# A change to a kernel

A Trainium2 kernel in Tile for eight cores. Each change is traced through the code before it is run; then its result is given, and at the end why.

## The inputs

From the reference program:

~~~python
D_MODEL = 1024
BATCH = 1
SEQ = 512
DEPTH = 1
MEM_LEN = 256
CONV_WIDTH = 512
CONV_K = 3
HG_HEADS = 4
HG_F = 128
HG_I = 128
HG_QK = HG_HEADS * HG_F
HG_WIDTH = HG_HEADS * HG_I
HG_CHUNK = 32
MEM_HEADS = 4
MEM_HEAD_DIM = 128
MEM_WIDTH = MEM_HEADS * MEM_HEAD_DIM
N_BRANCH = 3
BRANCH_WIDTH = 512
D_FF = 4 * D_MODEL
ALPHA = (2.0 * DEPTH) ** 0.25
BETA = (8.0 * DEPTH) ** -0.25
LN_EPS = 1e-5
RMS_EPS = 1e-6
IN_SPLITS = (CONV_WIDTH, CONV_WIDTH, CONV_WIDTH, HG_QK, HG_QK, HG_WIDTH, HG_WIDTH, MEM_WIDTH, D_MODEL, D_MODEL, D_MODEL)
IN_COLS = sum(IN_SPLITS)
kernel_name = "hybrid_conv_hgrn2_memattn_postnorm"
_drawn_inputs = setup_float32
def setup_float32(seed: int = 0) -> dict:
    key = jax.random.key(0)
    ks = jax.random.split(key, 20)
    nrm = jax.random.normal
    f32 = jnp.float32
    return {
        'x': nrm(ks[0], (BATCH, SEQ, D_MODEL), f32),
        'mem': nrm(ks[1], (BATCH, MEM_LEN, D_MODEL), f32),
        'lower_bounds': 0.02 * nrm(ks[2], (DEPTH, HG_QK), f32),
        'w_in': nrm(ks[3], (DEPTH, D_MODEL, IN_COLS), f32) * D_MODEL ** -0.5,
        'conv_w': nrm(ks[4], (DEPTH, CONV_K, CONV_WIDTH), f32) * CONV_K ** -0.5,
        'hg_norm_w': 1.0 + 0.02 * nrm(ks[5], (DEPTH, HG_I), f32),
        'w_mem_k': nrm(ks[6], (DEPTH, D_MODEL, MEM_WIDTH), f32) * D_MODEL ** -0.5,
        'w_mem_v': nrm(ks[7], (DEPTH, D_MODEL, MEM_WIDTH), f32) * (D_MODEL ** -0.5 * BETA),
        'w_branch': nrm(ks[8], (DEPTH, N_BRANCH, BRANCH_WIDTH, D_MODEL), f32) * (BRANCH_WIDTH ** -0.5 * BETA),
        'b_gate': 0.02 * nrm(ks[9], (DEPTH, N_BRANCH * D_MODEL), f32),
        'w_o': nrm(ks[10], (DEPTH, D_MODEL, D_MODEL), f32) * (D_MODEL ** -0.5 * BETA),
        'ln1_g': 1.0 + 0.02 * nrm(ks[11], (DEPTH, D_MODEL), f32),
        'ln1_b': 0.02 * nrm(ks[12], (DEPTH, D_MODEL), f32),
        'w_up': nrm(ks[13], (DEPTH, D_MODEL, D_FF), f32) * (D_MODEL ** -0.5 * BETA),
        'w_down': nrm(ks[14], (DEPTH, D_FF, D_MODEL), f32) * (D_FF ** -0.5 * BETA),
        'ln2_g': 1.0 + 0.02 * nrm(ks[15], (DEPTH, D_MODEL), f32),
        'ln2_b': 0.02 * nrm(ks[16], (DEPTH, D_MODEL), f32),
    }
def setup_float32(seed=0):
    import zlib
    import numpy as np
    out = dict(_drawn_inputs(seed))
    spreads = {}
    factors = {'mem': 6.068,
     'hg_norm_w': 64.0,
     'w_mem_k': 6.932,
     'w_mem_v': 5.81,
     'b_gate': 8.0,
     'ln1_g': 7.595,
     'ln1_b': 7.854,
     'ln2_g': 8.165,
     'ln2_b': 8.173}
    for name, (base, spread) in spreads.items():
        noise = np.random.default_rng([zlib.crc32(name.encode()), seed]).standard_normal(out[name].shape)
        drawn = base * np.exp(spread * noise) if base else spread * noise
        out[name] = __import__('jax').numpy.asarray(drawn.astype(out[name].dtype))
    for name, factor in factors.items():
        out[name] = (out[name] * factor).astype(out[name].dtype)
    return out
def setup_inputs():
    return {k: jnp.asarray(v).astype(jnp.bfloat16) for k, v in setup_float32(0).items()}
~~~

## The kernel

This version passes the check below. Parts that the changes do not touch are left out, as marked.

~~~python
import concourse.bass as bass
import concourse.tile as tile
from concourse import mybir
from concourse.masks import make_identity
ALL = ("core_a", "core_b", "hbm")
ALPHA = 2.0 ** 0.25
LN_EPS = 1e-5
RMS_EPS = 1e-6
AF = mybir.ActivationFunctionType
OP = mybir.AluOpType
F32 = mybir.dt.float32
BF = mybir.dt.bfloat16
U16 = mybir.dt.uint16
AX = mybir.AxisListType
def input_shard_spec():
    return {
        "conv_w": (None, None, ALL),
        "w_mem_k": (None, None, ("core_a", "core_b")),
        "w_mem_v": (None, None, ("core_a", "core_b")),
        "w_branch": (None, None, None, ALL),
        "w_o": (None, None, ALL),
        "w_up": (None, None, ALL),
        "w_down": (None, ALL, None),
    }
def kernel(tc, ins, outs):
    nc = tc.nc
    PE, ACT, DVE, POOL, SP = nc.tensor, nc.scalar, nc.vector, nc.gpsimd, nc.sync
    ET = mybir.EngineType
# ... lines 29 to 32 left out
    with tc.sbuf_pool(name="sb", bufs=1) as sb, tc.sbuf_pool(name="tfp", bufs=12) as ctx_tf, \
# ... lines 34 to 36 left out
        def T(shape, dt, name):
            return sb.tile(shape, dt, name=name)
        def TF(shape, dt, name):
            return ctx_tf.tile(shape, dt, name="tf")
        def P(shape=(128, 512), dt=F32):
            return pp.tile(list(shape), dt, name="ps")
        ev_a = T([64, 8, 512], BF, "ev_a")
        ev_b = T([128, 8, 256], BF, "ev_b")
        ev_c = T([128, 8, 256], BF, "ev_c")
        ev_m = [T([128, 8, 256], BF, f"ev_m{h}") for h in range(2)]
        ev_z = [T([128, 8, 256], BF, f"ev_z{h}") for h in range(2)]
        ev_s = [T([128, 2, 256], BF, f"ev_s{h}") for h in range(2)]
        ev_p = [T([128, 1024], BF, f"ev_p{t}") for t in range(4)]
        ev_oo = [T([128, 8, 256], BF, f"ev_oo{i}") for i in range(2)]
        ev_o = [ev_oo[t // 2][64 * (t % 2):64 * (t % 2) + 64, :, :] for t in range(4)]
        recv = [ev_a[:], ev_b[:], ev_c[:]] + [e[:] for e in ev_m + ev_z] + [e[0:16, :, :] for e in ev_s] + [e[:] for e in ev_p] + ev_o
        x_sb = T([128, 4, 1024], BF, "x_sb")
        for t in range(4):
            (ACT if t % 2 else SP).dma_start(out=x_sb[:, t, :], in_=x[t * 128:(t + 1) * 128, :])
        ACT.preload_act_table_set("natural_log_exp_and_others")
        warm = T([128, 512], BF, "warm")
        DVE.memset(warm[:], 0.0)
        ident = T([128, 128], BF, "ident")
        make_identity(nc, ident[:])
        scanm = T([128, 512], BF, "scanm")
        POOL.memset(scanm[:], 1.0)
        POOL.memset(scanm[:].rearrange("p (n c) -> p n c", c=128)[:, :, 0:1], 0.0)
        KV = T([128, 2, 640], BF, "KV")
        POOL.memset(KV[:], 0.0)
        xT = T([128, 8, 512], BF, "xT")
        pidg = POOL.partition_id()
        nw_b = T([128, 1], BF, "nw_b")
        POOL.dma_start(out=nw_b[:], in_=ins["hg_norm_w"][0].rearrange("(p o) -> p o", o=1))
        cw_b = T([64, 3], BF, "cw_b")
        POOL.dma_start(out=cw_b[:], in_=ins["conv_w"][0].rearrange("t c -> c t"))
        bg_b = T([128, 3], BF, "bg_b")
        POOL.dma_start(out=bg_b[:], in_=ins["b_gate"][0].rearrange("(b c) -> c b", b=3)[bass.ds(pidg * 128, 128), :])
        cmask = T([128, 4, 32], BF, "cmask")
        POOL.memset(cmask[:], 1.0)
        POOL.affine_select(out=cmask[:], in_=cmask[:], pattern=[[32, 4], [1, 32]], compare_op=OP.is_ge,
                           fill=0.0, base=0, channel_multiplier=-1)
# ... lines 78 to 81 left out
        eps_r = T([128, 2], F32, "eps_r")
# ... lines 83 to 87 left out
        POOL.memset(Sall[:, 0, :], 0.0)
        for e in ev_s:
            POOL.memset(e[:], 0.0)
        with tc.collective(replica_groups=groups, shared_outs=recv, sems=len(recv)) as cc, \
                tc.manual_schedule(engines={ET.PE, ET.Activation, ET.DVE, ET.SP, ET.Pool}):
            sem = list(cc.sems)
            s_a, s_b, s_c = sem[0:3]
            s_m, s_z, s_s, s_p, s_o = sem[3:5], sem[5:7], sem[7:9], sem[9:13], sem[13:17]
            def bcast(dst, src, sem, **kw):
                dst = dst[tuple([slice(None)] * len(dst.shape))]
                inc = cc.remote_dma_broadcast_einops(dst, src, remote_sem=sem, **kw)
                cc.wait_inc(sem, inc, acquire=[dst])
            pid = SP.partition_id()
            hd = pid // 2
            vh = pid % 2
            pidv = DVE.partition_id()
            pidt = PE.partition_id()
            def wcol(name, pieces):
                n = sum(p[1] for p in pieces)
                w = T([128, 8, n], BF, name)
                c = 0
                for off, k in pieces:
                    SP.dma_start(out=w[:, :, c:c + k],
                                 in_=w_in[:, bass.ds(off, k)].rearrange("(k p) n -> p k n", p=128))
                    c += k
                return w
# ... lines 114 to 122 left out
            wv = T([128, 8, 128], BF, "wv")
            def wmem(w, nm):
                SP.dma_start(out=w[:], in_=ins[nm][0].rearrange("(p k) n -> p k n", k=8))
            wmq = wcol("wmq", [(hd * 128 + o_mq, 128)])
# ... lines 127 to 136 left out
            SP.dma_start(out=wc[:], in_=wbr[2].rearrange("(r p) c -> p r c", p=128))
            gb1 = T([128, 2, 8], BF, "gb1")
            SP.dma_start(out=gb1[:, 0, :], in_=ins["ln1_g"][0].rearrange("(k p) -> p k", p=128))
            SP.dma_start(out=gb1[:, 1, :], in_=ins["ln1_b"][0].rearrange("(k p) -> p k", p=128))
            wup = T([128, 8, 512], BF, "wup")
            wo = T([128, 8, 128], BF, "wo")
            wdn = T([128, 4, 1024], BF, "wdn")
            gbo = T([128, 2, 128], BF, "gbo")
            gb2r = T([4, 2, 256], BF, "gb2r")
            def late_loads(which):
                if which == 0:
                    DVE.memset(wo[0:1, 0, 0:1], 0.0)
                    SP.dma_start(out=wo[:], in_=ins["w_o"][0].rearrange("(r p) c -> p r c", p=128))
                    SP.dma_start(out=wup[:, 0:4, :], in_=ins["w_up"][0][0:512].rearrange("(r p) c -> p r c", p=128))
                elif which == 1:
                    DVE.memset(wup[0:1, 4, 0:1], 0.0)
                    SP.dma_start(out=wup[:, 4:8, :], in_=ins["w_up"][0][512:1024].rearrange("(r p) c -> p r c", p=128))
                else:
                    DVE.memset(gbo[0:1, 0, 0:1], 0.0)
                    for i, nm in enumerate(("g", "b")):
                        SP.dma_start(out=gbo[:, i, :], in_=ins["ln1_" + nm][0][bass.ds(pid * 128, 128)]
                                     .rearrange("(o d) -> o d", o=1).to_broadcast([128, 128]))
                        SP.dma_start(out=gb2r[:, i, :], in_=ins["ln2_" + nm][0].rearrange("(c d) -> c d", c=4))
                    SP.dma_start(out=wdn[:], in_=ins["w_down"][0].rearrange("(r p) c -> p r c", p=128))
            pw_ = P()
            for _ in range(6):
                PE.matmul(pw_[:], lhsT=warm[:, 0:128], rhs=warm[:], start=True, stop=True)
            for t in range(4):
                p = P((128, 1024), BF)
                for k in range(8):
                    PE.transpose(p[:, k * 128:(k + 1) * 128], x_sb[:, t, k * 128:(k + 1) * 128], ident[:])
                for kk in range(2):
                    o = xT[:, 4 * kk:4 * kk + 4, t * 128:(t + 1) * 128]
                    i_ = p[:, kk * 512:(kk + 1) * 512].rearrange("p (k t) -> p k t", k=4)
                    if kk:
                        ACT.copy(out=o, in_=i_)
                    else:
                        DVE.tensor_copy(out=o, in_=i_)
            own = bass.ds((pidt % 2) * 256, 256)
            ownv = bass.ds((pidv % 2) * 256, 256)
            def proj(w, m=128):
                p = P()
                for k in range(8):
                    PE.matmul(p[:m, :], lhsT=w[:, k, 0:m], rhs=xT[:, k, :], start=(k == 0), stop=(k == 7))
                return p
            def proj_own(w):
                p = P((128, 256))
                for k in range(8):
                    PE.matmul(p[:], lhsT=w[:, k, :], rhs=xT[:, k, own], start=(k == 0), stop=(k == 7))
                return p
            pf = proj(wf)
            fc = TF([128, 512], F32, "fc")
            DVE.tensor_scalar(out=fc[:], in0=pf[:], scalar1=-44.0, scalar2=None, op0=OP.max)
            ef = TF([128, 512], F32, "ef")
            ACT.activation(out=ef[:], in_=fc[:], func=AF.Exp, scale=-1.0)
            Lf = TF([128, 512], F32, "Lf")
            ACT.activation(out=Lf[:], in_=ef[:], func=AF.Ln, bias=1.0)
            cs = TF([128, 512], F32, "cs")
# ... lines 195 to 292 left out
            ca = TF([64, 512], F32, "ca")
            def tap(k):
                DVE.scalar_tensor_tensor(out=ca[:], in0=upad[:, k:k + 512], scalar=cw[:, k:k + 1], in1=ca[:],
                                         op0=OP.mult, op1=OP.add)
# ... lines 297 to 336 left out
            KT = T([128, 256], BF, "KT")
# ... lines 338 to 373 left out
            for t in range(2):
                DVE.tensor_scalar(out=pn[:, t, :], in0=pe[:, t, :], scalar1=sm[:, t:t + 1], scalar2=None, op0=OP.mult)
            DVE.tensor_copy(out=Vm[:], in_=pv_[:].rearrange("p (t d) -> p t d", t=2))
            def tok(h):
                return slice(256 * h, 256 * h + 256)
            gate = [T([128, 512], BF, f"gate{b}") for b in range(3)]
            pgt = {}
            def gates(b, h):
                pgt[b, h] = p = P((128, 256))
                for k in range(8):
                    PE.matmul(p[:], lhsT=wg[b][:, k, :], rhs=xT[:, k, tok(h)], start=(k == 0), stop=(k == 7))
                ACT.activation(out=gate[b][:, tok(h)], in_=p[:], func=AF.Sigmoid, bias=bg[:, b:b + 1])
            gates(0, 0)
            pT = P(dt=BF)
            for m in range(2):
                for t in range(2):
                    PE.transpose(pT[:, (m * 2 + t) * 128:(m * 2 + t + 1) * 128], pn[:, t, m * 128:(m + 1) * 128], ident[:])
            pnT = T([128, 2, 256], BF, "pnT")
            DVE.tensor_copy(out=pnT[:], in_=pT[:].rearrange("p (m t) -> p m t", m=2))
# ... lines 393 to 397 left out
            DVE.tensor_copy(out=yc[:], in_=pO[:])
            bcast(ev_c, yc[:], s_c, repeat="R p f -> S p R f")
            late_loads(0)
            gates(2, 0)
            gates(0, 1)
            gates(1, 1)
            gbL = T([128, 8, 128], BF, "gbL")
            POOL.memset(gbL[:], 0.0)
            sumR = T([128, 4, 64], BF, "sumR")
            POOL.memset(sumR[:], 0.0)
            e01 = T([128, 2, 128], BF, "e01")
            POOL.memset(e01[:], 0.0)
# ... lines 410 to 422 left out
            POOL.memset(pair[:], 1.0 / 1024)
            pvw = pair[:].rearrange("q (p c) -> q p c", c=4)
            POOL.affine_select(out=pvw, in_=pvw, pattern=[[-4, 32], [0, 4]], compare_op=OP.is_ge, fill=0.0, base=0,
                               channel_multiplier=1)
            POOL.affine_select(out=pvw, in_=pvw, pattern=[[4, 32], [0, 4]], compare_op=OP.is_ge, fill=0.0, base=3,
                               channel_multiplier=-1)
            DVE.tensor_copy(out=gbL[:, :, 0:1], in_=gb1[:, 0, :].unsqueeze(2))
            DVE.tensor_copy(out=gbL[:, :, 32:33], in_=gb1[:, 1, :].unsqueeze(2))
            g1o = T([128, 1], F32, "g1o")
            DVE.tensor_copy(out=g1o[:], in_=gb1[:, 0, bass.ds(pidv, 1)])
            for h in range(2):
                if h:
                    gates(2, 1)
                    ACT.preload_act_table_set("natural_log_exp_and_others")
                pc, pa, pb = P((128, 256)), P((128, 256)), P((128, 256))
                for r in range(8):
                    PE.matmul(pa[:], lhsT=wa[:, r, :], rhs=ev_a[:, r, tok(h)], start=(r == 0), stop=(r == 7))
                for hh in range(4):
                    PE.matmul(pb[:], lhsT=wb[:, hh, :], rhs=ev_b[:, 2 * hh + h, :], start=(hh == 0), stop=(hh == 3))
                for hh in range(4):
                    PE.matmul(pc[:], lhsT=wc[:, hh, :], rhs=ev_c[:, 2 * hh + h, :], start=(hh == 0), stop=(hh == 3))
                mc, ma, mb = (T([128, 256], BF, f"m{c}{h}") for c in "cab")
                DVE.tensor_tensor(out=ma[:], in0=pa[:], in1=gate[0][:, tok(h)], op=OP.mult)
                DVE.tensor_tensor(out=mb[:], in0=pb[:], in1=gate[1][:, tok(h)], op=OP.mult)
                DVE.tensor_tensor(out=mb[:], in0=mb[:], in1=ma[:], op=OP.add)
                DVE.tensor_tensor(out=mc[:], in0=pc[:], in1=gate[2][:, tok(h)], op=OP.mult)
                DVE.tensor_tensor(out=mb[:], in0=mb[:], in1=mc[:], op=OP.add)
                bcast(ev_m[h], mb[:], s_m[h], repeat="R p f -> S p R f")
                if h == 0:
                    late_loads(1)
            z = T([128, 512], BF, "z")
            zg = T([128, 512], BF, "zg")
            z2 = T([128, 512], BF, "z2")
            zt = T([128, 4, 128], BF, "zt")
            st = [T([2, 2, 256], BF, f"st{h}") for h in range(2)]
            for h in range(2):
                pw = P((128, 256))
                for r in range(8):
                    PE.matmul(pw[:], lhsT=wo[:, r, :], rhs=ev_m[h][:, r, :], start=(r == 0), stop=(r == 7))
                DVE.scalar_tensor_tensor(out=z[:, tok(h)], in0=xT[:, bass.ds(pidv, 1), tok(h)].rearrange("p o t -> p (o t)"),
                                         scalar=ALPHA, in1=pw[:], op0=OP.mult, op1=OP.add)
                DVE.tensor_scalar(out=zg[:, tok(h)], in0=z[:, tok(h)], scalar1=g1o[:], scalar2=None, op0=OP.mult)
                bcast(ev_z[h], zg[:, tok(h)], s_z[h], repeat="R p f -> S p R f")
                ACT.activation(out=z2[:, tok(h)], in_=z[:, tok(h)], func=AF.Square)
                if h == 0:
                    pgb = P()
                    for k in range(8):
                        PE.matmul(pgb[:], lhsT=gbL[:, k, :], rhs=wup[:, k, :], start=(k == 0), stop=(k == 7))
                    corrL = T([128, 512], BF, "corrL")
                    ACT.copy(out=corrL[:], in_=pgb[:])
            late_loads(2)
            for h in range(2):
                pst = P((128, 256))
                PE.matmul(pst[:], lhsT=e01[:, 0, :], rhs=z[:, tok(h)], start=True, stop=False)
                PE.matmul(pst[:], lhsT=e01[:, 1, :], rhs=z2[:, tok(h)], start=False, stop=True)
                DVE.tensor_copy(out=st[h][:, 0, :], in_=pst[:2, :])
                DVE.tensor_tensor(out=st[h][:, 1, :], in0=pst[:2, :], in1=st[h][:, 0, :], op=OP.subtract)
                bcast(ev_s[h][0:16, :, :], st[h][:], s_s[h], repeat="R p h f -> S (p R) h f")
            pzt = P(dt=BF)
            for t in range(4):
                PE.transpose(pzt[:, t * 128:(t + 1) * 128], z[:, t * 128:(t + 1) * 128], ident[:])
            ACT.copy(out=zt[:], in_=pzt[:].rearrange("p (t d) -> p t d", t=4))
            ab = T([128, 2, 128], F32, "ab")
            POOL.tensor_scalar(out=ab[:], in0=gbo[:], scalar1=ALPHA, scalar2=None, op0=OP.mult)
            R16 = T([128, 16], BF, "R16")
            DVE.tensor_reduce(out=R16[:], in_=ident[:].rearrange("q (r p) -> q p r", p=16), axis=AX.X, op=OP.add)
            for c in range(4):
                DVE.tensor_copy(out=sumR[:, c, :].rearrange("q (p c) -> q p c", c=4)[:, :, c:c + 1], in_=R16[:].unsqueeze(2))
# ... lines 491 to 494 left out
            xr = T([128, 4, 128], F32, "xr")
            pu = [[None] * 4 for _ in range(2)]
            def up(h, m):
                pu[h][m] = P((128, 256))
                for r in range(8):
                    PE.matmul(pu[h][m][:], lhsT=wup[:, r, m * 128:(m + 1) * 128], rhs=ev_z[h][:, r, :],
                              start=(r == 0), stop=False)
            ptm_ = P((128, 8))
            def up_stats(h):
                ptm = ptm_[:, 4 * h:4 * h + 4]
                pst = P((128, 512))
                for i in range(2):
                    for hl in range(2):
                        PE.matmul(pst[:, i * 256:(i + 1) * 256], lhsT=sel[:, i, :], rhs=ev_s[h][:, hl, :],
                                  start=(hl == 0), stop=(hl == 1))
                for t2 in range(2):
                    for hl in range(2):
                        PE.matmul(ptm[:, 2 * t2:2 * t2 + 2], lhsT=ev_s[h][:, hl, t2 * 128:(t2 + 1) * 128],
                                  rhs=sel[:, :, 0], start=(hl == 0), stop=(hl == 1))
                var = TF([64, 256], F32, "var")
                ACT.activation(out=var[:], in_=pst[0:64, 0:256], func=AF.Square)
                DVE.tensor_scalar(out=corrR[h][0:1, :], in0=pst[0:1, 0:256], scalar1=-1.0, scalar2=None, op0=OP.mult)
                DVE.tensor_tensor(out=var[:], in0=pst[0:64, 256:512], in1=var[:], op=OP.subtract)
                DVE.tensor_scalar(out=var[:], in0=var[:], scalar1=0.0, scalar2=None, op0=OP.max)
                ACT.activation(out=var[:], in_=var[:], func=AF.Ln, bias=eps_r[0:64, 1:2])
                ACT.activation(out=corrR[h][32:33, :], in_=var[32:33, :], func=AF.Exp, scale=0.5)
                tm = T([128, 2, 2], F32, f"tm{h}")
                DVE.tensor_copy(out=tm[:], in_=ptm.rearrange("p (t i) -> p t i", i=2))
                vt = T([128, 2, 2], F32, f"vt{h}")
                DVE.tensor_tensor(out=vt[:, :, 0:1], in0=tm[:, :, 0:1], in1=tm[:, :, 0:1], op=OP.mult)
                DVE.tensor_tensor(out=vt[:, :, 0:1], in0=tm[:, :, 1:2], in1=vt[:, :, 0:1], op=OP.subtract)
                DVE.tensor_scalar(out=vt[:, :, 0:1], in0=vt[:, :, 0:1], scalar1=0.0, scalar2=LN_EPS,
                                  op0=OP.max, op1=OP.add)
                ACT.activation(out=vt[:, :, 1:2], in_=vt[:, :, 0:1], func=AF.Ln)
                ACT.activation(out=vt[:, :, 1:2], in_=vt[:, :, 1:2], func=AF.Exp, scale=-0.5)
                DVE.reciprocal(out=r2[:, 2 * h:2 * h + 2].unsqueeze(2), in_=vt[:, :, 0:1])
                for t2 in range(2):
                    t = 2 * h + t2
                    POOL.tensor_scalar(out=xr[:, t, :], in0=zt[:, t, :], scalar1=tm[:, t2, 0:1],
                                       scalar2=vt[:, t2, 1:2], op0=OP.subtract, op1=OP.mult)
                for i, op in enumerate((OP.mult, OP.add)):
                    POOL.tensor_tensor(out=xr[:, 2 * h:2 * h + 2, :], in0=xr[:, 2 * h:2 * h + 2, :],
                                       in1=ab[:, i, :].unsqueeze(1).to_broadcast([128, 2, 128]), op=op)
            def up_end(h):
                for m in range(4):
                    PE.matmul(pu[h][m][:], lhsT=corrL[:, m * 128:(m + 1) * 128], rhs=corrR[h][:], start=False, stop=True)
                    ru = TF([128, 256], F32, "ru")
                    ACT.activation(out=ru[:], in_=pu[h][m][:], func=AF.Relu)
                    if m % 2:
                        ACT.activation(out=hT[:, m, tok(h)], in_=ru[:], func=AF.Square)
                    else:
                        DVE.tensor_tensor(out=hT[:, m, tok(h)], in0=ru[:], in1=ru[:], op=OP.mult)
            up(0, 0)
            up(0, 1)
            up_stats(0)
            up(0, 2)
            up(0, 3)
            up_stats(1)
            up(1, 0)
            up_end(0)
            for m in (1, 2, 3):
                up(1, m)
            up_end(1)
            part = [T([128, 1024], BF, f"part{t}") for t in range(4)]
            def down(t, between=None):
                for c in range(2):
                    if c and between:
                        between()
                    p = P()
                    for m in range(4):
                        PE.matmul(p[:], lhsT=hT[:, m, t * 128:(t + 1) * 128], rhs=wdn[:, m, c * 512:(c + 1) * 512],
                                  start=(m == 0), stop=(m == 3))
                    o = part[t][:, c * 512:(c + 1) * 512]
                    if t == 3:
                        DVE.scalar_tensor_tensor(out=o, in0=p[:], scalar=r2[:, t:t + 1], in1=xr3[:, c * 512:(c + 1) * 512],
                                                 op0=OP.mult, op1=OP.add)
                    elif c:
                        DVE.tensor_scalar(out=o, in0=p[:], scalar1=r2[:, t:t + 1], scalar2=None, op0=OP.mult)
                    else:
                        ACT.activation(out=o, in_=p[:], func=AF.Copy, scale=r2[:, t:t + 1])
                if t < 3:
                    own = part[t][:, bass.ds(pidv * 128, 128)]
                    DVE.tensor_tensor(out=own, in0=own, in1=xr[:, t, :], op=OP.add)
                bcast(ev_p[t], part[t][:], s_p[t], rearrange="R (S p) d -> S (R p) d")
            def red(g):
                y = P((128, 256))
                for c in range(4):
                    for t2 in range(2):
                        PE.matmul(y[64 * t2:64 * t2 + 64, :], lhsT=sumR[:, c, :],
                                  rhs=ev_p[2 * g + t2][:, c * 256:(c + 1) * 256], start=(c == 0), stop=(c == 3))
                ss = T([128, 2], F32, f"ss{g}")
                jk = TF([128, 256], F32, "jk")
                ACT.activation(out=jk[:], in_=y[:], func=AF.Square, accum_out=ss[:, 1:2])
                DVE.tensor_reduce(out=ss[:, 0:1], in_=y[:], axis=AX.X, op=OP.add)
                return y, ss
            def ln2a(g, y, ss):
                q = P((128, 2))
                PE.matmul(q[:], lhsT=pair[:], rhs=ss[:], start=True, stop=True)
                mv = T([128, 2], F32, f"mv{g}")
                DVE.tensor_scalar(out=mv[:, 0:1], in0=q[:, 0:1], scalar1=q[:, 0:1], scalar2=None, op0=OP.mult)
                DVE.tensor_scalar(out=mv[:, 0:1], in0=q[:, 1:2], scalar1=mv[:, 0:1], scalar2=0.0,
                                  op0=OP.subtract, op1=OP.max)
                ACT.activation(out=mv[:, 1:2], in_=mv[:, 0:1], func=AF.Ln, bias=eps_r[:, 1:2])
                ACT.activation(out=mv[:, 1:2], in_=mv[:, 1:2], func=AF.Exp, scale=-0.5)
                return y, q, mv
            def ln2b(g, y, q, mv):
                yn = TF([128, 256], F32, "yn")
                DVE.scalar_tensor_tensor(out=yn[:], in0=y[:], scalar=q[:, 0:1], in1=gb2[:, 0, :],
                                         op0=OP.subtract, op1=OP.mult)
                yo = T([128, 256], BF, f"yo{g}")
                DVE.scalar_tensor_tensor(out=yo[:], in0=yn[:], scalar=mv[:, 1:2], in1=gb2[:, 1, :],
                                         op0=OP.mult, op1=OP.add)
                for t2 in range(2):
                    bcast(ev_o[2 * g + t2], yo[64 * t2:64 * t2 + 64, :], s_o[2 * g + t2], repeat="R p f -> S p R f")
            ov = out.rearrange("(t r p) (c d) -> t (p c) r d", t=4, r=8, c=4)
            def store(t):
                (ACT if t % 2 else SP).dma_start(out=ov[t], in_=ev_o[t])
            gb2 = T([128, 2, 256], BF, "gb2")
            xr3 = T([128, 1024], F32, "xr3")
            POOL.memset(xr3[:], 0.0)
# ... lines 615 to 617 left out
            for i in range(2):
                PE.matmul(pg2[:, i * 256:(i + 1) * 256], lhsT=E4[:], rhs=gb2r[:, i, :], start=True, stop=True)
            ACT.copy(out=gb2[:], in_=pg2[:].rearrange("p (i d) -> p i d", i=2))
            down(1)
            down(2)
            ys, yq = red(0), []
            down(3, lambda: yq.extend(ln2a(0, *ys)))
            ln2b(0, *yq)
            ln2b(1, *ln2a(1, *red(1)))
            for t in range(4):
                store(t)
~~~

## The check

Each version is built for the chip and then run in the instruction-level simulator with its race detector on. The run must end, and the outputs must be finite and agree with the reference within bounds. A version can fail by a data race, a semaphore race, a deadlock, NaN or inf, wrong values, a read of memory that it has not written, or a refusal by the build. The simulator fills memory that was never written with NaN and refuses most reads of bytes that still belong to an earlier tile. Tile gives a tile its slot at its first write; tiles of one tag take their slots in the order in which the code first writes them, while other ready work may be reordered; a deadlock over slots is found when the kernel is built.

## Change 1, to the kernel above

~~~diff
--- before.py
+++ after.py
@@ -43,16 +43,17 @@
         ev_a = T([64, 8, 512], BF, "ev_a")
         ev_b = T([128, 8, 256], BF, "ev_b")
         ev_c = T([128, 8, 256], BF, "ev_c")
-        ev_m = [T([128, 8, 256], BF, f"ev_m{h}") for h in range(2)]
-        ev_z = [T([128, 8, 256], BF, f"ev_z{h}") for h in range(2)]
+        ev_m = [T([128, 8, 128], BF, f"ev_m{q}") for q in range(4)]
+        zall = T([128, 8, 514], BF, "zall")
+        ev_z = [zall[:, :, 2 + 128 * q:130 + 128 * q] for q in range(4)]
         ev_s = [T([128, 2, 256], BF, f"ev_s{h}") for h in range(2)]
         ev_p = [T([128, 1024], BF, f"ev_p{t}") for t in range(4)]
         ev_oo = [T([128, 8, 256], BF, f"ev_oo{i}") for i in range(2)]
         ev_o = [ev_oo[t // 2][64 * (t % 2):64 * (t % 2) + 64, :, :] for t in range(4)]
-        recv = [ev_a[:], ev_b[:], ev_c[:]] + [e[:] for e in ev_m + ev_z] + [e[0:16, :, :] for e in ev_s] + [e[:] for e in ev_p] + ev_o
+        recv = [ev_a[:], ev_b[:], ev_c[:]] + [e[:] for e in ev_m] + ev_z + [e[0:16, :, :] for e in ev_s] + [e[:] for e in ev_p] + ev_o
         x_sb = T([128, 4, 1024], BF, "x_sb")
         for t in range(4):
-            (ACT if t % 2 else SP).dma_start(out=x_sb[:, t, :], in_=x[t * 128:(t + 1) * 128, :])
+            (ACT if t else SP).dma_start(out=x_sb[:, t, :], in_=x[t * 128:(t + 1) * 128, :])
         ACT.preload_act_table_set("natural_log_exp_and_others")
         warm = T([128, 512], BF, "warm")
         DVE.memset(warm[:], 0.0)
@@ -92,7 +93,7 @@
                 tc.manual_schedule(engines={ET.PE, ET.Activation, ET.DVE, ET.SP, ET.Pool}):
             sem = list(cc.sems)
             s_a, s_b, s_c = sem[0:3]
-            s_m, s_z, s_s, s_p, s_o = sem[3:5], sem[5:7], sem[7:9], sem[9:13], sem[13:17]
+            s_m, s_z, s_s, s_p, s_o = sem[3:7], sem[7:11], sem[11:13], sem[13:17], sem[17:21]
             def bcast(dst, src, sem, **kw):
                 dst = dst[tuple([slice(None)] * len(dst.shape))]
                 inc = cc.remote_dma_broadcast_einops(dst, src, remote_sem=sem, **kw)
@@ -141,27 +142,26 @@
             wup = T([128, 8, 512], BF, "wup")
             wo = T([128, 8, 128], BF, "wo")
             wdn = T([128, 4, 1024], BF, "wdn")
+            SP.dma_start(out=wo[:], in_=ins["w_o"][0].rearrange("(r p) c -> p r c", p=128))
             gbo = T([128, 2, 128], BF, "gbo")
             gb2r = T([4, 2, 256], BF, "gb2r")
             def late_loads(which):
                 if which == 0:
-                    DVE.memset(wo[0:1, 0, 0:1], 0.0)
-                    SP.dma_start(out=wo[:], in_=ins["w_o"][0].rearrange("(r p) c -> p r c", p=128))
-                    SP.dma_start(out=wup[:, 0:4, :], in_=ins["w_up"][0][0:512].rearrange("(r p) c -> p r c", p=128))
+                    DVE.memset(wup[0:1, 0, 0:1], 0.0)
+                    SP.dma_start(out=wup[:], in_=ins["w_up"][0].rearrange("(r p) c -> p r c", p=128))
                 elif which == 1:
-                    DVE.memset(wup[0:1, 4, 0:1], 0.0)
-                    SP.dma_start(out=wup[:, 4:8, :], in_=ins["w_up"][0][512:1024].rearrange("(r p) c -> p r c", p=128))
-                else:
                     DVE.memset(gbo[0:1, 0, 0:1], 0.0)
                     for i, nm in enumerate(("g", "b")):
                         SP.dma_start(out=gbo[:, i, :], in_=ins["ln1_" + nm][0][bass.ds(pid * 128, 128)]
                                      .rearrange("(o d) -> o d", o=1).to_broadcast([128, 128]))
                         SP.dma_start(out=gb2r[:, i, :], in_=ins["ln2_" + nm][0].rearrange("(c d) -> c d", c=4))
+                else:
+                    DVE.memset(wdn[0:1, 0, 0:1], 0.0)
                     SP.dma_start(out=wdn[:], in_=ins["w_down"][0].rearrange("(r p) c -> p r c", p=128))
             pw_ = P()
             for _ in range(6):
                 PE.matmul(pw_[:], lhsT=warm[:, 0:128], rhs=warm[:], start=True, stop=True)
-            for t in range(4):
+            def xtr(t):
                 p = P((128, 1024), BF)
                 for k in range(8):
                     PE.transpose(p[:, k * 128:(k + 1) * 128], x_sb[:, t, k * 128:(k + 1) * 128], ident[:])
@@ -172,6 +172,19 @@
                         ACT.copy(out=o, in_=i_)
                     else:
                         DVE.tensor_copy(out=o, in_=i_)
+            pf = P()
+            def ftile(t):
+                for k in range(8):
+                    PE.matmul(pf[:, t * 128:(t + 1) * 128], lhsT=wf[:, k, :], rhs=xT[:, k, t * 128:(t + 1) * 128],
+                              start=(k == 0), stop=(k == 7))
+            xtr(0)
+            xtr(1)
+            xtr(2)
+            ftile(0)
+            ftile(1)
+            xtr(3)
+            ftile(2)
+            ftile(3)
             own = bass.ds((pidt % 2) * 256, 256)
             ownv = bass.ds((pidv % 2) * 256, 256)
             def proj(w, m=128):
@@ -184,7 +197,6 @@
                 for k in range(8):
                     PE.matmul(p[:], lhsT=w[:, k, :], rhs=xT[:, k, own], start=(k == 0), stop=(k == 7))
                 return p
-            pf = proj(wf)
             fc = TF([128, 512], F32, "fc")
             DVE.tensor_scalar(out=fc[:], in0=pf[:], scalar1=-44.0, scalar2=None, op0=OP.max)
             ef = TF([128, 512], F32, "ef")
@@ -376,13 +388,13 @@
             DVE.tensor_copy(out=Vm[:], in_=pv_[:].rearrange("p (t d) -> p t d", t=2))
             def tok(h):
                 return slice(256 * h, 256 * h + 256)
-            gate = [T([128, 512], BF, f"gate{b}") for b in range(3)]
+            gate = T([128, 3, 512], BF, "gate")
             pgt = {}
             def gates(b, h):
                 pgt[b, h] = p = P((128, 256))
                 for k in range(8):
                     PE.matmul(p[:], lhsT=wg[b][:, k, :], rhs=xT[:, k, tok(h)], start=(k == 0), stop=(k == 7))
-                ACT.activation(out=gate[b][:, tok(h)], in_=p[:], func=AF.Sigmoid, bias=bg[:, b:b + 1])
+                ACT.activation(out=gate[:, b, tok(h)], in_=p[:], func=AF.Sigmoid, bias=bg[:, b:b + 1])
             gates(0, 0)
             pT = P(dt=BF)
             for m in range(2):
@@ -400,9 +412,6 @@
             late_loads(0)
             gates(2, 0)
             gates(0, 1)
-            gates(1, 1)
-            gbL = T([128, 8, 128], BF, "gbL")
-            POOL.memset(gbL[:], 0.0)
             sumR = T([128, 4, 64], BF, "sumR")
             POOL.memset(sumR[:], 0.0)
             e01 = T([128, 2, 128], BF, "e01")
@@ -426,62 +435,66 @@
                                channel_multiplier=1)
             POOL.affine_select(out=pvw, in_=pvw, pattern=[[4, 32], [0, 4]], compare_op=OP.is_ge, fill=0.0, base=3,
                                channel_multiplier=-1)
-            DVE.tensor_copy(out=gbL[:, :, 0:1], in_=gb1[:, 0, :].unsqueeze(2))
-            DVE.tensor_copy(out=gbL[:, :, 32:33], in_=gb1[:, 1, :].unsqueeze(2))
+            for i in range(2):
+                DVE.tensor_copy(out=zall[:, :, i:i + 1], in_=gb1[:, i, :].unsqueeze(2))
+            cgb = T([128, 4, 128], BF, "cgb")
+            POOL.memset(cgb[:], 0.0)
             g1o = T([128, 1], F32, "g1o")
             DVE.tensor_copy(out=g1o[:], in_=gb1[:, 0, bass.ds(pidv, 1)])
-            for h in range(2):
-                if h:
-                    gates(2, 1)
-                    ACT.preload_act_table_set("natural_log_exp_and_others")
-                pc, pa, pb = P((128, 256)), P((128, 256)), P((128, 256))
+            def branch(q):
+                h, c0 = q // 2, 128 * (q % 2)
+                p3 = P((128, 3, 128))
                 for r in range(8):
-                    PE.matmul(pa[:], lhsT=wa[:, r, :], rhs=ev_a[:, r, tok(h)], start=(r == 0), stop=(r == 7))
+                    PE.matmul(p3[:, 0, :], lhsT=wa[:, r, :], rhs=ev_a[:, r, 128 * q:128 * q + 128], start=(r == 0), stop=(r == 7))
                 for hh in range(4):
-                    PE.matmul(pb[:], lhsT=wb[:, hh, :], rhs=ev_b[:, 2 * hh + h, :], start=(hh == 0), stop=(hh == 3))
+                    PE.matmul(p3[:, 1, :], lhsT=wb[:, hh, :], rhs=ev_b[:, 2 * hh + h, c0:c0 + 128], start=(hh == 0), stop=(hh == 3))
                 for hh in range(4):
-                    PE.matmul(pc[:], lhsT=wc[:, hh, :], rhs=ev_c[:, 2 * hh + h, :], start=(hh == 0), stop=(hh == 3))
-                mc, ma, mb = (T([128, 256], BF, f"m{c}{h}") for c in "cab")
-                DVE.tensor_tensor(out=ma[:], in0=pa[:], in1=gate[0][:, tok(h)], op=OP.mult)
-                DVE.tensor_tensor(out=mb[:], in0=pb[:], in1=gate[1][:, tok(h)], op=OP.mult)
-                DVE.tensor_tensor(out=mb[:], in0=mb[:], in1=ma[:], op=OP.add)
-                DVE.tensor_tensor(out=mc[:], in0=pc[:], in1=gate[2][:, tok(h)], op=OP.mult)
-                DVE.tensor_tensor(out=mb[:], in0=mb[:], in1=mc[:], op=OP.add)
-                bcast(ev_m[h], mb[:], s_m[h], repeat="R p f -> S p R f")
-                if h == 0:
-                    late_loads(1)
+                    PE.matmul(p3[:, 2, :], lhsT=wc[:, hh, :], rhs=ev_c[:, 2 * hh + h, c0:c0 + 128], start=(hh == 0), stop=(hh == 3))
+                m3 = TF([128, 3, 128], BF, "m3")
+                DVE.tensor_tensor(out=m3[:], in0=p3[:], in1=gate[:, :, 128 * q:128 * q + 128], op=OP.mult)
+                mb = T([128, 128], BF, f"mb{q}")
+                DVE.tensor_tensor(out=mb[:], in0=m3[:, 0, :], in1=m3[:, 1, :], op=OP.add)
+                DVE.tensor_tensor(out=mb[:], in0=mb[:], in1=m3[:, 2, :], op=OP.add)
+                bcast(ev_m[q], mb[:], s_m[q], repeat="R p f -> S p R f")
             z = T([128, 512], BF, "z")
             zg = T([128, 512], BF, "zg")
             z2 = T([128, 512], BF, "z2")
             zt = T([128, 4, 128], BF, "zt")
             st = [T([2, 2, 256], BF, f"st{h}") for h in range(2)]
-            for h in range(2):
-                pw = P((128, 256))
+            def mix(q, pw=None):
+                tq = slice(128 * q, 128 * q + 128)
+                if pw is None:
+                    pw = P((128, 128))[:]
                 for r in range(8):
-                    PE.matmul(pw[:], lhsT=wo[:, r, :], rhs=ev_m[h][:, r, :], start=(r == 0), stop=(r == 7))
-                DVE.scalar_tensor_tensor(out=z[:, tok(h)], in0=xT[:, bass.ds(pidv, 1), tok(h)].rearrange("p o t -> p (o t)"),
-                                         scalar=ALPHA, in1=pw[:], op0=OP.mult, op1=OP.add)
-                DVE.tensor_scalar(out=zg[:, tok(h)], in0=z[:, tok(h)], scalar1=g1o[:], scalar2=None, op0=OP.mult)
-                bcast(ev_z[h], zg[:, tok(h)], s_z[h], repeat="R p f -> S p R f")
-                ACT.activation(out=z2[:, tok(h)], in_=z[:, tok(h)], func=AF.Square)
-                if h == 0:
-                    pgb = P()
-                    for k in range(8):
-                        PE.matmul(pgb[:], lhsT=gbL[:, k, :], rhs=wup[:, k, :], start=(k == 0), stop=(k == 7))
-                    corrL = T([128, 512], BF, "corrL")
-                    ACT.copy(out=corrL[:], in_=pgb[:])
-            late_loads(2)
-            for h in range(2):
+                    PE.matmul(pw, lhsT=wo[:, r, :], rhs=ev_m[q][:, r, :], start=(r == 0), stop=(r == 7))
+                DVE.scalar_tensor_tensor(out=z[:, tq], in0=xT[:, bass.ds(pidv, 1), tq].rearrange("p o t -> p (o t)"),
+                                         scalar=ALPHA, in1=pw, op0=OP.mult, op1=OP.add)
+                DVE.tensor_scalar(out=zg[:, tq], in0=z[:, tq], scalar1=g1o[:], scalar2=None, op0=OP.mult)
+                bcast(ev_z[q], zg[:, tq], s_z[q], repeat="R p f -> S p R f")
+                ACT.activation(out=z2[:, tq], in_=z[:, tq], func=AF.Square)
+            def stats(h):
                 pst = P((128, 256))
                 PE.matmul(pst[:], lhsT=e01[:, 0, :], rhs=z[:, tok(h)], start=True, stop=False)
                 PE.matmul(pst[:], lhsT=e01[:, 1, :], rhs=z2[:, tok(h)], start=False, stop=True)
                 DVE.tensor_copy(out=st[h][:, 0, :], in_=pst[:2, :])
                 DVE.tensor_tensor(out=st[h][:, 1, :], in0=pst[:2, :], in1=st[h][:, 0, :], op=OP.subtract)
                 bcast(ev_s[h][0:16, :, :], st[h][:], s_s[h], repeat="R p h f -> S (p R) h f")
-            pzt = P(dt=BF)
-            for t in range(4):
-                PE.transpose(pzt[:, t * 128:(t + 1) * 128], z[:, t * 128:(t + 1) * 128], ident[:])
-            ACT.copy(out=zt[:], in_=pzt[:].rearrange("p (t d) -> p t d", t=4))
+                pzt = P((128, 256), BF)
+                for t2 in range(2):
+                    t = 2 * h + t2
+                    PE.transpose(pzt[:, t2 * 128:(t2 + 1) * 128], z[:, t * 128:(t + 1) * 128], ident[:])
+                ACT.copy(out=zt[:, 2 * h:2 * h + 2, :], in_=pzt[:].rearrange("p (t d) -> p t d", t=2))
+            branch(0)
+            branch(1)
+            gates(1, 1)
+            gates(2, 1)
+            ACT.preload_act_table_set("natural_log_exp_and_others")
+            mix(0)
+            mix(1)
+            branch(2)
+            stats(0)
+            branch(3)
+            late_loads(1)
             ab = T([128, 2, 128], F32, "ab")
             POOL.tensor_scalar(out=ab[:], in0=gbo[:], scalar1=ALPHA, scalar2=None, op0=OP.mult)
             R16 = T([128, 16], BF, "R16")
@@ -495,13 +508,16 @@
             xr = T([128, 4, 128], F32, "xr")
             pu = [[None] * 4 for _ in range(2)]
             def up(h, m):
-                pu[h][m] = P((128, 256))
+                pu[h][m] = P()
                 for r in range(8):
-                    PE.matmul(pu[h][m][:], lhsT=wup[:, r, m * 128:(m + 1) * 128], rhs=ev_z[h][:, r, :],
-                              start=(r == 0), stop=False)
-            ptm_ = P((128, 8))
+                    lo = 2 if h else 0
+                    PE.matmul(pu[h][m][:, lo:258], lhsT=wup[:, r, m * 128:(m + 1) * 128],
+                              rhs=zall[:, r, 256 * h + lo:256 * h + 258], start=(r == 0), stop=(r == 7), skip_group_check=True)
+                if h == 0:
+                    ACT.copy(out=cgb[:, m, :].rearrange("p (i c) -> p i c", c=32)[:, 0:2, 0:1],
+                             in_=pu[h][m][:, 0:2].unsqueeze(2))
             def up_stats(h):
-                ptm = ptm_[:, 4 * h:4 * h + 4]
+                ptm = P((128, 4))
                 pst = P((128, 512))
                 for i in range(2):
                     for hl in range(2):
@@ -519,7 +535,7 @@
                 ACT.activation(out=var[:], in_=var[:], func=AF.Ln, bias=eps_r[0:64, 1:2])
                 ACT.activation(out=corrR[h][32:33, :], in_=var[32:33, :], func=AF.Exp, scale=0.5)
                 tm = T([128, 2, 2], F32, f"tm{h}")
-                DVE.tensor_copy(out=tm[:], in_=ptm.rearrange("p (t i) -> p t i", i=2))
+                DVE.tensor_copy(out=tm[:], in_=ptm[:].rearrange("p (t i) -> p t i", i=2))
                 vt = T([128, 2, 2], F32, f"vt{h}")
                 DVE.tensor_tensor(out=vt[:, :, 0:1], in0=tm[:, :, 0:1], in1=tm[:, :, 0:1], op=OP.mult)
                 DVE.tensor_tensor(out=vt[:, :, 0:1], in0=tm[:, :, 1:2], in1=vt[:, :, 0:1], op=OP.subtract)
@@ -537,23 +553,35 @@
                                        in1=ab[:, i, :].unsqueeze(1).to_broadcast([128, 2, 128]), op=op)
             def up_end(h):
                 for m in range(4):
-                    PE.matmul(pu[h][m][:], lhsT=corrL[:, m * 128:(m + 1) * 128], rhs=corrR[h][:], start=False, stop=True)
+                    PE.matmul(pu[h][m][:, 2:258], lhsT=corrL[:, m * 128:(m + 1) * 128], rhs=corrR[h][:], start=False, stop=True,
+                              skip_group_check=True)
                     ru = TF([128, 256], F32, "ru")
-                    ACT.activation(out=ru[:], in_=pu[h][m][:], func=AF.Relu)
+                    ACT.activation(out=ru[:], in_=pu[h][m][:, 2:258], func=AF.Relu)
                     if m % 2:
                         ACT.activation(out=hT[:, m, tok(h)], in_=ru[:], func=AF.Square)
                     else:
                         DVE.tensor_tensor(out=hT[:, m, tok(h)], in0=ru[:], in1=ru[:], op=OP.mult)
+            corrL = T([128, 512], BF, "corrL")
+            pw23 = P((128, 2, 128))
             up(0, 0)
+            up_stats(0)
             up(0, 1)
-            up_stats(0)
+            mix(2, pw23[:, 0, :])
             up(0, 2)
+            mix(3, pw23[:, 1, :])
+            late_loads(2)
             up(0, 3)
+            pcl = P(dt=BF)
+            for m in range(4):
+                PE.transpose(pcl[:, m * 128:(m + 1) * 128], cgb[:, m, :], ident[:])
+            ACT.copy(out=corrL[:], in_=pcl[:])
+            up_end(0)
+            stats(1)
+            up(1, 0)
+            up(1, 1)
             up_stats(1)
-            up(1, 0)
-            up_end(0)
-            for m in (1, 2, 3):
-                up(1, m)
+            up(1, 2)
+            up(1, 3)
             up_end(1)
             part = [T([128, 1024], BF, f"part{t}") for t in range(4)]
             def down(t, between=None):
@@ -576,36 +604,37 @@
                     own = part[t][:, bass.ds(pidv * 128, 128)]
                     DVE.tensor_tensor(out=own, in0=own, in1=xr[:, t, :], op=OP.add)
                 bcast(ev_p[t], part[t][:], s_p[t], rearrange="R (S p) d -> S (R p) d")
-            def red(g):
-                y = P((128, 256))
+            def red(tiles):
+                n = 64 * len(tiles)
+                y = P((128, 256))[0:n, :]
                 for c in range(4):
-                    for t2 in range(2):
-                        PE.matmul(y[64 * t2:64 * t2 + 64, :], lhsT=sumR[:, c, :],
-                                  rhs=ev_p[2 * g + t2][:, c * 256:(c + 1) * 256], start=(c == 0), stop=(c == 3))
-                ss = T([128, 2], F32, f"ss{g}")
-                jk = TF([128, 256], F32, "jk")
-                ACT.activation(out=jk[:], in_=y[:], func=AF.Square, accum_out=ss[:, 1:2])
-                DVE.tensor_reduce(out=ss[:, 0:1], in_=y[:], axis=AX.X, op=OP.add)
-                return y, ss
-            def ln2a(g, y, ss):
-                q = P((128, 2))
-                PE.matmul(q[:], lhsT=pair[:], rhs=ss[:], start=True, stop=True)
-                mv = T([128, 2], F32, f"mv{g}")
+                    for i, t in enumerate(tiles):
+                        PE.matmul(y[64 * i:64 * i + 64, :], lhsT=sumR[:, c, :],
+                                  rhs=ev_p[t][:, c * 256:(c + 1) * 256], start=(c == 0), stop=(c == 3))
+                ss = T([n, 2], F32, f"ss{tiles[0]}")
+                jk = TF([n, 256], F32, "jk")
+                ACT.activation(out=jk[:], in_=y, func=AF.Square, accum_out=ss[:, 1:2])
+                DVE.tensor_reduce(out=ss[:, 0:1], in_=y, axis=AX.X, op=OP.add)
+                return tiles, n, y, ss
+            def ln2a(tiles, n, y, ss):
+                q = P((128, 2))[0:n, :]
+                PE.matmul(q, lhsT=pair[0:n, 0:n], rhs=ss[:], start=True, stop=True)
+                mv = T([n, 2], F32, f"mv{tiles[0]}")
                 DVE.tensor_scalar(out=mv[:, 0:1], in0=q[:, 0:1], scalar1=q[:, 0:1], scalar2=None, op0=OP.mult)
                 DVE.tensor_scalar(out=mv[:, 0:1], in0=q[:, 1:2], scalar1=mv[:, 0:1], scalar2=0.0,
                                   op0=OP.subtract, op1=OP.max)
-                ACT.activation(out=mv[:, 1:2], in_=mv[:, 0:1], func=AF.Ln, bias=eps_r[:, 1:2])
+                ACT.activation(out=mv[:, 1:2], in_=mv[:, 0:1], func=AF.Ln, bias=eps_r[0:n, 1:2])
                 ACT.activation(out=mv[:, 1:2], in_=mv[:, 1:2], func=AF.Exp, scale=-0.5)
-                return y, q, mv
-            def ln2b(g, y, q, mv):
-                yn = TF([128, 256], F32, "yn")
-                DVE.scalar_tensor_tensor(out=yn[:], in0=y[:], scalar=q[:, 0:1], in1=gb2[:, 0, :],
+                return tiles, n, y, q, mv
+            def ln2b(tiles, n, y, q, mv):
+                yn = TF([n, 256], F32, "yn")
+                DVE.scalar_tensor_tensor(out=yn[:], in0=y, scalar=q[:, 0:1], in1=gb2[0:n, 0, :],
                                          op0=OP.subtract, op1=OP.mult)
-                yo = T([128, 256], BF, f"yo{g}")
-                DVE.scalar_tensor_tensor(out=yo[:], in0=yn[:], scalar=mv[:, 1:2], in1=gb2[:, 1, :],
+                yo = T([n, 256], BF, f"yo{tiles[0]}")
+                DVE.scalar_tensor_tensor(out=yo[:], in0=yn[:], scalar=mv[:, 1:2], in1=gb2[0:n, 1, :],
                                          op0=OP.mult, op1=OP.add)
-                for t2 in range(2):
-                    bcast(ev_o[2 * g + t2], yo[64 * t2:64 * t2 + 64, :], s_o[2 * g + t2], repeat="R p f -> S p R f")
+                for i, t in enumerate(tiles):
+                    bcast(ev_o[t], yo[64 * i:64 * i + 64, :], s_o[t], repeat="R p f -> S p R f")
             ov = out.rearrange("(t r p) (c d) -> t (p c) r d", t=4, r=8, c=4)
             def store(t):
                 (ACT if t % 2 else SP).dma_start(out=ov[t], in_=ev_o[t])
@@ -620,9 +649,13 @@
             ACT.copy(out=gb2[:], in_=pg2[:].rearrange("p (i d) -> p i d", i=2))
             down(1)
             down(2)
-            ys, yq = red(0), []
-            down(3, lambda: yq.extend(ln2a(0, *ys)))
-            ln2b(0, *yq)
-            ln2b(1, *ln2a(1, *red(1)))
+            ra, la = red([0, 1]), []
+            down(3, lambda: la.extend(ln2a(*ra)))
+            rc = red([2])
+            ln2b(*la)
+            lc = ln2a(*rc)
+            rb = red([3])
+            ln2b(*lc)
+            ln2b(*ln2a(*rb))
             for t in range(4):
                 store(t)
~~~

### Trace

1. Hunks in order.
- `ev_m` becomes four [128,8,128] tiles. `ev_z` becomes four column slices of `zall` [128,8,514]. `recv` changes to match, and three x loads move to ACT.
- Semaphore slices are recut to 21.
- The `wo` load moves early, and the late loads are regrouped.
- x transposes become `xtr`. `pf` is filled by four `ftile` groups in one bank.
- `gate` becomes one [128,3,512] tile.
- `gates(1,1)` moves, and `gbL` goes.
- g and b go into `zall` columns 0:2, and `cgb` is new. `branch(q)`, `mix(q)` and `stats(h)` replace the loops, and `pw23` shares a bank between two mixes.
- `up` takes 258 columns, `ptm` is a tile of its own, `corrL` comes from transposes, and the order is new.
- `red`, `ln2a` and `ln2b` take tile lists.

2. Receive list: 3 + 4 + 4 + 2 + 4 + 4 = 21. The slices 3:7, 7:11, 11:13, 13:17 and 17:21 match that order. Each semaphore serves one broadcast, since m, z, s, p and o are each indexed by their own q, h or t. Could two increments meet one wait? `ev_o[t]` with `s_o[t]` uses t=0,1 from the first list, then 2, then 3, each once. No sharing exists.

3. `zall` slices: q=0 covers 2:130, q=1 130:258, q=2 258:386, q=3 386:514. The DVE writes columns 0 and 1 of each of the 8 rows, bytes 0 to 3 of a 1028-byte row. The first remote byte is 4. Even if a peer landed data while the DVE writes g, the bytes are disjoint. The rows are now 256 B; the Trainium skill's DMA page says transfers below 512 B cost a read-modify-write. It gives this as a line-rate matter and names no corruption of neighbours.

4. Front part. `xtr(0..2)` write xT tiles 0 to 2, then `ftile(0)` and `ftile(1)` read them; `xtr(3)` comes before `ftile(3)`. `pf` gets start at k=0 in each 128-column group. Does the second start destroy the first? The PSUM page of the Trainium skill says `first_mm` clears bits and not data, and group 0 is finished before group 1 starts. The DVE reads `pf[:]` after all four. `wf` is not in a printed line, but `proj(wf)` stood near here, so it exists by then; only the position moves past the transposes.

5. Loads. `wo` is written by the DMA alone, before `mix(0)`. `wup[0:1,0,0:1]` memset, then a full DMA, is a tracked overwrite. gbo and gb2r load in `late_loads(1)`, before `ab` reads gbo and before E4 reads gb2r. `late_loads(2)` fills wdn before any printed `down`. All three calls remain, in order 0, 1, 2.

6. Gates. `branch(0)` and `branch(1)` read all three gates for tokens 0:256. (0,0) and (2,0) are printed. (1,0) is in an omitted part, which the earlier h=0 trip also needed. `gates(0,1)` is printed earlier, and (1,1) and (2,1) stand between `branch(1)` and `branch(2)`. So `branch(2)` at columns 256:384 and `branch(3)` at 384:512 find them written. The table preload follows the last Sigmoid.

7. `branch(q)`: p3 is 3*128*4 = 1536 B, in one bank. Three groups close one after another, and the DVE reads after the third. q=2 gives h=1, c0=0, reading `ev_b[:, 2*hh+1, 0:128]` and ev_a 256:384; q=3 gives c0=128. m3 is 768 B in the tf slot. Its product reads one PSUM input and one SBUF input, which is legal.

8. `mix`: q=0 and 1 take fresh banks. For 2 and 3, pw23 columns 0:128 and 128:256 share a bank. Can the `mix(3)` matmul collide with the DVE reading the `mix(2)` half? Same-bank accesses of two engines within one tensor are serialized by the framework, and `up(0,2)` lies between. The start of `mix(3)` leaves data intact.

9. `up(0,m)`: rhs is `zall[:, r, 0:258]`, giving 258 fp32 = 1032 B. The columns read are g, b, q0 and q1, all written or acquired before. `up(1,m)`: lo=2, rhs 258:514 is 256 columns into 2:258, so the widths agree. `up_end` adds onto 2:258 with start=False. The bits there were set by the eight matmuls, and no other start hits those banks. `stop` at r=7 comes before that addition, which `skip_group_check` is passed to allow; the flag itself changes no data, as `last_mm` has no effect.

10. corrL values. `pu[0][m][:,0:2]` is, per up channel, the sum over (r,p) of wup times g or b, with gb1 laid out `(k p) -> p k` like wup's `(r p)`. The copy puts them at cgb columns 0 and 32. Transposing gives rows 0 and 32 with zeros elsewhere, from the POOL memset. The old gbL had columns 0 and 32 too, so corrR rows 0 and 32 meet the same partners. The bf16 rounding happens once in both versions. pcl is bf16 with a bf16 identity.

11. PSUM slots. pp's count is not printed; take eight. First writes run pu00, ptm, pst, pu01, pw23, pu02, pu03, pcl, then `stats(1)` pst. The ninth needs pu00 or a freed bank; ptm and pst are already drained, and pu00 is freed by `up_end(0)`, which precedes it on the PE. Next come pzt, pu10, pu11, ptm, pst, pu12 and pu13. The most held by them is four pu tiles plus short ones. No cycle appears.

12. Cross-core waits. `up_stats(0)` needs every core's `stats(0)`, which precedes it everywhere. `up_end(0)` on the PE waits for no other core's work later than `mix(3)`. `up(0,2)` at worst also waits for z2 if tracking is coarse; z2 is sent in `mix(2)`, already issued. `up_stats(1)` follows `stats(1)`. POOL's xr work for h=0 needs ab (gbo, from SP) and zt from `stats(0)`, both earlier. Every core runs the same order.

13. `stats(h)` writes zt halves before `up_stats(h)` reads `zt[:, 2h+t2]`. z and z2 for 256:512 come from `mix(2)` and `mix(3)`.

14. Tail. `red([0,1])` has n=128, and `red([2])` and `red([3])` have n=64 at partitions 0:64. `pair[0:64,0:64]` keeps whole groups of four, and gb2 rows repeat with period four, so rows 0:64 suit tile 3, which formerly sat at 64:128. Names ss0/ss2/ss3 and yo0/yo2/yo3 are distinct. `red([3])` on the DVE waits for all `down(3)` sends, which are already issued. The deferred `ln2b(*lc)` holds y2 and q2 only, so banks suffice.

15. Space: zall adds 32 B and yo 512 B, while gbL to cgb saves 1024 B and the m tiles save about 2 KiB. The total falls.

16. Weighing: no fault found. The riskiest new access is the DVE write to `zall` columns 0:2 beside remote writes, together with `up(0,m)` reading across both. It is closed by `ev_z = [zall[:, :, 2 + 128 * q:130 + 128 * q] ...]` and by the acquire of each slice in `bcast` before `up(0,0)`. What remains is builder behaviour around strided shared outputs and the unprinted pool count. The forecast is a pass.

Verdict before the run: it passes the check (chance of passing: 82 in 100).

### Result

The version passed the check.

## Why change 1 passed

A near version read memory that it had not written, or went out of bounds:

~~~text
concourse.bass_interp.WorkerFailure: Worker process crashed during simulation: 1 (exit code 1), 2 (exit code 1), 3 (exit code 1), 4 (exit code 1), 5 (exit code 1), 6 (exit code 1), 7 (exit code 1), 8 (exit code 1)
Worker 1 raised RuntimeError: Attempt to read data for sbuf tensor gbo_213 (id: 57) accessed memory that's uninitialized
(The other workers' errors are in this exception's `raised`, and on stderr.)
~~~

From that version to this one:

~~~diff
--- before.py
+++ after.py
@@ -150,5 +150,5 @@
                     DVE.memset(wup[0:1, 0, 0:1], 0.0)
                     SP.dma_start(out=wup[:], in_=ins["w_up"][0].rearrange("(r p) c -> p r c", p=128))
-                else:
+                elif which == 1:
                     DVE.memset(gbo[0:1, 0, 0:1], 0.0)
                     for i, nm in enumerate(("g", "b")):
@@ -156,4 +156,6 @@
                                      .rearrange("(o d) -> o d", o=1).to_broadcast([128, 128]))
                         SP.dma_start(out=gb2r[:, i, :], in_=ins["ln2_" + nm][0].rearrange("(c d) -> c d", c=4))
+                else:
+                    DVE.memset(wdn[0:1, 0, 0:1], 0.0)
                     SP.dma_start(out=wdn[:], in_=ins["w_down"][0].rearrange("(r p) c -> p r c", p=128))
             pw_ = P()
@@ -493,4 +495,5 @@
             stats(0)
             branch(3)
+            late_loads(1)
             ab = T([128, 2, 128], F32, "ab")
             POOL.tensor_scalar(out=ab[:], in0=gbo[:], scalar1=ALPHA, scalar2=None, op0=OP.mult)
@@ -567,4 +570,5 @@
             up(0, 2)
             mix(3, pw23[:, 1, :])
+            late_loads(2)
             up(0, 3)
             pcl = P(dt=BF)
@@ -580,5 +584,4 @@
             up(1, 3)
             up_end(1)
-            late_loads(1)
             part = [T([128, 1024], BF, f"part{t}") for t in range(4)]
             def down(t, between=None):
~~~

The easiest place to break was the point where the late loads stand in the code. `POOL.tensor_scalar(out=ab[:], in0=gbo[:], ...)` reads all of `gbo`, and dependencies follow code order, so a load written later cannot feed it. In this version `late_loads(1)` stands directly before `ab`. Its branch does the memset and the two `SP.dma_start(out=gbo[:, i, :], ...)` for i = 0 and 1, which cover the tile.

The near version had the `gbo` and `gb2r` loads in the `else` branch, together with `wdn`, and its `late_loads(1)` stood after `up_end(1)`, behind the read. Nothing had written `gbo` when `ab` was computed, and the message names it: "Attempt to read data for sbuf tensor gbo_213 ... uninitialized". The message does not name the reader; the `ab` instruction is the likely one, being the only printed read of `gbo`. The split leaves `wdn` in `late_loads(2)`, which still precedes every `down`, and `gb2r` is loaded before the `E4` matmuls.

The deciding rule, that a read such as this one needs an earlier write of its bytes, comes from the check and the message.

The other new accesses hold as well. `zall` columns 0:2 are written by DVE, and each `ev_z` slice begins at column 2 or later and is acquired by its `bcast` before `up` reads it.

The trace in hindsight. The forecast was right. Step 5 decided it: `gbo` and `gb2r` load in `late_loads(1)`, before `ab`, and `wdn` before any `down`.

Step 1 is false in "three x loads move to ACT": the loads for t=1 and t=3 were already on ACT, so only the one for t=2 moves.

Step 4 is false in "the position moves past the transposes": `proj(wf)` stood after all four groups of transposes, and `ftile(0)` and `ftile(1)` now stand before `xtr(3)`.

Step 11 lists `ptm` before `pst`, but slots follow first writes, and `up_stats` writes `pst` first. Swapping the two does not change its count.

Step 12 names loosely in "z2 is sent in `mix(2)`": it holds for the slice `ev_z[2]`, which `up(0,2)` could wait for, and not for the tile `z2`, which stays local and feeds `stats`.

Step 15 is right that `yo` adds 512 B, since three tiles of 512 B replace two, but it leaves out the small `ss` and `mv` tiles, which also grow from two to three each. The fall in the total still stands.

Step 16 is false in "the acquire of each slice in `bcast` before `up(0,0)`": only slices 0 and 1 are acquired there. Slices 2 and 3 are acquired in `mix(2)` and `mix(3)`, after `up(0,0)` and before `up(1,0)`, the first to read them.

Step 11 assumed eight `pp` slots, a guess on left-out lines. The pass settles the doubts over bank slots and over the strided shared slices for this simulator; a chip was not run.

To carry over. When delayed loads are regrouped and their calls moved, check for each tile in each branch that the call stands in the code before that tile's first reader, including readers on engines outside the matmul path.
